# A change to a kernel

A Trainium2 kernel in raw Bass. Each change is traced through the code before it is run; then its result is given, and at the end why.

## The inputs

From the reference program:

~~~python
D_MODEL = 1024
BATCH = 1
SEQ = 512
DEPTH = 2
CHUNK = 64
Q_BLOCK = 128
ATT_HEADS = 8
ATT_HEAD_DIM = 64
ATT_WIDTH = ATT_HEADS * ATT_HEAD_DIM
IDX_HEADS = 8
IDX_HEAD_DIM = 64
TOPK_MAX = 256
POOL_GROUPS = 4
POOL_GROUP_DIM = 64
POOL_WIDTH = POOL_GROUPS * POOL_GROUP_DIM
POOL_WINDOWS = (2, 4, 8, 16)
CONV_WIDTH = 256
CONV_KERNEL = 31
MIX_WIDTH = ATT_WIDTH + POOL_WIDTH + CONV_WIDTH
IN_SIZES = (ATT_WIDTH, ATT_WIDTH, ATT_WIDTH,
            IDX_HEADS * IDX_HEAD_DIM, IDX_HEAD_DIM, IDX_HEADS,
            POOL_WIDTH,
            2 * CONV_WIDTH)
N_IN = sum(IN_SIZES)
N_GROUPS = 4
EXPERTS_PER_GROUP = 4
EXPERT_HIDDEN = 512
TOP_K_EXPERTS = 2
EPS = 1e-6
kernel_name = "hybrid_dsa_pool_conformer_hiermoe"
_drawn_inputs = setup_inputs
def setup_inputs(seed: int = 0) -> dict:
    key = jax.random.key(seed)
    ks = jax.random.split(key, 24)
    f32 = jnp.float32
    n = lambda k, shape: jax.random.normal(k, shape, f32)
    L, D, G, E, H = DEPTH, D_MODEL, N_GROUPS, EXPERTS_PER_GROUP, EXPERT_HIDDEN
    return {
        "x": n(ks[0], (BATCH, SEQ, D)),
        "norm1_g": 1.0 + 0.02 * n(ks[1], (L, D)),
        "w_in": n(ks[2], (L, D, N_IN)) * D ** -0.5,
        "pool_w": n(ks[3], (L, POOL_GROUPS, POOL_GROUP_DIM, POOL_GROUP_DIM)) * POOL_GROUP_DIM ** -0.5,
        "pool_scale": 1.0 + 0.02 * n(ks[4], (L, POOL_WIDTH)),
        "dw_w": n(ks[5], (L, CONV_KERNEL, CONV_WIDTH)) * CONV_KERNEL ** -0.5,
        "dw_b": 0.02 * n(ks[6], (L, CONV_WIDTH)),
        "conv_ln_g": 1.0 + 0.02 * n(ks[7], (L, CONV_WIDTH)),
        "conv_ln_b": 0.02 * n(ks[8], (L, CONV_WIDTH)),
        "pw_w": n(ks[9], (L, CONV_WIDTH, CONV_WIDTH)) * CONV_WIDTH ** -0.5,
        "pw_b": 0.02 * n(ks[10], (L, CONV_WIDTH)),
        "w_out": n(ks[11], (L, MIX_WIDTH, D)) * MIX_WIDTH ** -0.5,
        "norm2_g": 1.0 + 0.02 * n(ks[12], (L, D)),
        "rg_w": n(ks[13], (L, D, G)) * D ** -0.5,
        "rg_b": 0.01 * n(ks[14], (L, G)),
        "re_w": n(ks[15], (L, D, G * E)) * D ** -0.5,
        "re_b": 0.01 * n(ks[16], (L, G * E)),
        "w_gate": n(ks[17], (L, G, E, D, H)) * D ** -0.5,
        "w_up": n(ks[18], (L, G, E, D, H)) * D ** -0.5,
        "w_down": n(ks[19], (L, G, E, H, D)) * H ** -0.5,
        "final_g": 1.0 + 0.02 * n(ks[20], (D,)),
    }
def setup_inputs(seed=0):
    import zlib
    import numpy as np
    out = dict(_drawn_inputs(seed))
    spreads = {}
    factors = {'re_b': 2.879, 'final_g': 2.957}
    for name, (base, spread) in spreads.items():
        noise = np.random.default_rng([zlib.crc32(name.encode()), seed]).standard_normal(out[name].shape)
        drawn = base * np.exp(spread * noise) if base else spread * noise
        out[name] = __import__('jax').numpy.asarray(drawn.astype(out[name].dtype))
    for name, factor in factors.items():
        out[name] = (out[name] * factor).astype(out[name].dtype)
    return out
~~~

## The kernel

This version passes the check below. Parts that the changes do not touch are left out, as marked.

~~~python
from contextlib import ExitStack
import numpy as np
import concourse.bass as bass
from concourse import mybir
F32 = mybir.dt.float32
F32R = mybir.dt.float32r
I32 = mybir.dt.int32
ALU = mybir.AluOpType
ACT = mybir.ActivationFunctionType
AX = mybir.AxisListType.X
P = 128
D = 1024
SEQ = 512
DEPTH = 2
TT = SEQ // P
# ... lines 16 to 22 left out
NG, NE, TOPE = 4, 4, 2
E = NG * NE
HID = 512
EPS = 1e-6
ATT_SCALE = float(HD) ** -0.5
IDX_SCALE = float(HD) ** -0.5 * float(HEADS) ** -0.5
# ... lines 29 to 36 left out
PIECES_MIX = PIECES_IN + 8
PIECES_E = 12
PIECES_L = PIECES_MIX + E * PIECES_E
RAW = 12
SHARE = 4
RING_E = 2 * RAW
DEEP = 16
FIRST = RING_E + DEEP
HOT_AT = 5
RAW_EARLY = 8
FIRST_SLOTS = (*range(RAW_EARLY), *range(RAW, RAW + 6), *range(RAW_EARLY, RAW), *range(RING_E, FIRST), *range(RAW + 6, RING_E))
SPL = 4
G = 32
SG = 2
CAP = SG * G
QC = D // 4
EXTRA = TOPE * SEQ // (CAP + 1)
LAST = 2
STORED = E - LAST
ZERO_ROW = STORED * CAP
SUM_BANK = (2, 4, 6, 0)
Y_BANK = (6, 0)
D_BANK = 0
AHEAD = 4
HI_AHEAD = 1
# ... lines 62 to 67 stand in the diff
PAIRS = HEADS // 2
UNITS = TT * PAIRS
FILL = {1: 15, 2: 12, 3: 6, 4: 4, 5: 6}
HEAD_UNITS = TT * HEADS
TAPS_V = 2 * TAPS
TAPS_QI = (6, 3, 3, 0)
TAPS_KI = (6, 6, 6, 6)
TAPS_FRONT = 57
DOTS = [(2 * j + d, b) for j in range(HEADS // 2) for d, b in ((0, 1), (1, 2), (0, 3), (1, 1), (0, 2), (1, 3))]
DOTS_THREES = {3: 6, 5: 1, 7: 1, 9: 2, 11: 1, 13: 1, 15: 2, 17: 1, 19: 1, 21: 2}
DOTS_SPLIT = (3, 11, 19)
OUT_SPLIT = (2, 5, 8, 13)
OUT_ORDER = (4, 5, 6, 7, 0, 1, 2, 3)
TOPK_ROUND_OF = (13, 14, 15)
VECS = TAPS + 5
V_DWB, V_LNG, V_LNB, V_PWB, V_PSC = range(TAPS, TAPS + 5)
C_ID, C_TRI, C_ONE, C_IOTA = 0, 128, 256, 384
C_REV, C_TOK, C_PW, C_PH = 512, 516, 520, 522
# ... lines 86 to 92 stand in the diff
A_HROW = 0
A_QT, A_KT = 0, 2048
A_V = 4096
A_KI = 6144
A_P = A_KI
A_HPAD = 7168
A_ACC = A_HPAD + 2 * 542
A_SQ = A_ACC + 1024
A_U = A_SQ + 1024
A_UT = A_U + 2 * 528
A_SC = A_UT + 2 * 528
A_MB0 = A_SC + SCORES
A_L = A_MB0 + 128
A_PT = A_L + 1024
A_O = A_PT + 1024
A_N = A_O + 512
def trunk(nc, t, out):
    with ExitStack() as ctx:
        def sb(name, shape, dt=F32):
            return ctx.enter_context(nc.sbuf_tensor(name, shape, dt))
        def sem(name):
            return ctx.enter_context(nc.semaphore(name))
        arena = sb("arena", [P, A_N])
        x = sb("x_sb", [P, TT, D])
        with nc.sbuf_tensor("deep", [P, DEEP, 2, 512], F32) as deep:
            pass
        a_hi = sb("a_hi", [P, DC, SEQ], F32R)
        a_lo = sb("a_lo", [P, DC, SEQ], F32R)
        w_hi = sb("w_hi", [P, SPL, 1024], F32R)
        w_lo = sb("w_lo", [P, SPL, 1024], F32R)
        raw = sb("raw", [P, RAW, 1024])
        gain = sb("gain", [P, D])
        cst = sb("cst", [P, C_N])
        pw = sb("pw", [P, 2, CW])
        pbd = sb("pbd", [P, DEPTH, 2, P])
        rw_flat = sb("rw", [P, DEPTH * DC * 20 + RW_COLS - 20])
        rw = rw_flat[:, 0:DEPTH * DC * 20].rearrange("p (l c n) -> p l c n", l=DEPTH, c=DC)
        first_of = sb("first_of", [P, E])
        rb = sb("rb", [P, DEPTH, 20])
        chan = sb("chan", [P, DEPTH, 2, VECS])
        widx = sb("widx", [P, TT, HEADS])
        top8 = sb("top8", [P, 3, 8])
        stat = sb("stat", [P, 2, HEAD_UNITS])
        lnv = sb("lnv", [P, 3, TT])
        rinv = sb("rinv", [P, HEADS])
        nrm = sb("nrm", [P, 4, TT])
        tab = sb("tab", [P, SG, E], I32)
        tab_over = sb("tab_over", [P, EXTRA], I32)
        tabf = sb("tabf", [P, 2 * E])
        warm = sb("warm", [P, 2 + 2 * DEPTH])
        yidx = sb("yidx", [P, 2, TOPE, TT], I32)
        e2k = sb("e2k", [P, TOPE, TT])
        p2k = sb("p2k", [P, TOPE, TT])
        last = sb("last", [P, LAST, TOPE, TT])
# ... lines 147 to 152 stand in the diff
        gates = sb("gates", [P, TOPE, TT])
        ps = ctx.enter_context(nc.psum_tensor("ps", [P, 8, 512], F32))
# ... lines 155 to 160 stand in the diff
                return v.rearrange("p (a n) -> p a n", a=dims[0])
            return v
        hrow = ar(A_HROW, 4096, TT, D)
        qT, kT = ar(A_QT, 2048, 4, SEQ), ar(A_KT, 2048, 4, SEQ)
        qiT, v_sb = ar(A_V, 2048, 4, SEQ), ar(A_V, 2048, 4, SEQ)
        kiT, wT = ar(A_KI, 512), ar(A_KI + 512, 512)
        hpad = ar(A_HPAD, 1084, 2, 542)
        acc = ar(A_ACC, 1024, 2, SEQ)
        sq = ar(A_SQ, 1024, 2, SEQ)
        u = ar(A_U, 1056, 2, 528)
        ut = ar(A_UT, 1056, 2, 528)
        mask = [arena[:, A_MB0:A_MB0 + P]] + [arena[:, A_SC + SC_AT[b]:A_SC + SC_AT[b] + KEYS[b]] for b in range(1, TT)]
        lsb = ar(A_L, 1024, 2, 512)
        probs = [lsb, ar(A_P, 1024, 2, 512)]
        pTs = [ar(A_PT, 1024, 2, 512), gain[:].rearrange("p (a n) -> p a n", a=2)]
        osb = ar(A_O, 512)
        vrows = ar(A_PT, DEPTH * CW, DEPTH, CW)
        pl = hpad[:, :, 30:542]
        xg = gain[:, 0:CAP * 8]
        xT = [ar(A_V + e * CAP * 8, CAP * 8) for e in range(2)]
        actT = [ar(A_V + 2 * CAP * 8, CAP * 4), pw[:].rearrange("p a n -> p (a n)")[:, 0:CAP * 4]]
        slu = ar(A_O, CAP * 4, SG, P)
        ysb = ar(A_L, CAP * 8)
        xg_over, slu_over, act_over = ar(A_V, D), ar(A_V + 1024, HID), ar(A_V + 1536, HID)
# ... lines 185 to 187 left out
        y_hi = [[a_hi[0:CAP, 2 * x + h, :] for h in range(2)] for x in range(LAST)]
        y_lo = [[a_lo[0:CAP, 2 * x + h, :] for h in range(2)] for x in range(LAST)]
        squares = ar(A_SC, D)
        zeros = ar(A_SC, D)
# ... lines 192 to 195 left out
        ident = cst[:, C_ID:C_ID + P]
        ones = cst[:, C_ONE:C_ONE + P]
        tri = cst[:, C_TRI:C_TRI + P]
# ... lines 199 to 206 left out
        R = {}
        for name, dims in (("lg", (TT, 20)), ("gd", (TT, 4)), ("ge", (TT, 4)), ("ei", (TT, 4)), ("t4", (TT, 4)), ("og", (TT, 4)),
# ... lines 209 to 212 left out
                           ("c2", (TOPE, TT)), ("d2", (TOPE, TT)), ("ex", (E,)), ("cum", (E,)), ("base", (E,)), ("oe", (EXTRA,)), ("count", (E,)),
                           ("hot", (TT * TOPE, 2 * E))):
            n = int(np.prod(dims))
# ... lines 216 to 225 left out
        assert EXTRA * E <= 2 * TOPE * TT * E
        R["cmp"] = arena[:, tm_at:tm_at + EXTRA * E].rearrange("p (j e) -> p j e", j=EXTRA)
        assert at <= A_SC + SCORES, at
        head = sb("head", [P, 2, 16])[:]
# ... lines 230 to 244 left out
        y_zero = sem("y_zero")
# ... lines 246 to 253 left out
        rlog_ready, lgt_set, rtok_ready, exp_in, exp_out, route_set, pos_ready, hot_set, tab_ready, tab_set, ovx_set = (
            sem(n) for n in ("rlog_ready", "lgt_set", "rtok_ready", "exp_in", "exp_out", "route_set", "pos_ready", "hot_set",
                             "tab_ready", "tab_set", "ovx_set"))
        tabf_set = sem("tabf_set")
        h2_stored = sem("h2_stored")
        xg_in = [sem(f"xg_in{s}") for s in range(SG)]
        xt_set, silu_set, mul_set, at_set, y_set, y_stored = (
            sem(n) for n in ("xt_set", "silu_set", "mul_set", "at_set", "y_set", "y_stored"))
# ... lines 262 to 266 left out
        class Over:
            def __init__(self, tag):
# ... lines 269 to 278 left out
                self.y_stored = sem(f"y_stored{tag}")
# ... lines 280 to 283 left out
        slot_of, turn, before = [], [], []
        for n in range(DEPTH * PIECES_L):
            k = n % PIECES_L - PIECES_MIX
            if k < 0:
                slot = k % RAW
            elif k < FIRST:
                slot = FIRST_SLOTS[k]
            else:
                slot = (k - FIRST) % RING_E
            same = [k for k in range(n) if slot_of[k] == slot]
            slot_of.append(slot)
# ... lines 295 to 300 left out
        def at_slot(slot, w=1024):
            if slot >= RING_E:
                return deep[:, slot - RING_E]
            if slot >= RAW:
                return side[slot - RAW]
            return raw[:, slot, 0:w].rearrange("p (a n) -> p a n", a=2)
# ... lines 307 to 320 left out
        def load_over(sp, O, n, sources):
# ... lines 322 to 324 left out
            for b, src in enumerate(sources):
                sp.dma_start(dst[G * b:G * b + G], src.rearrange("a p (h n) -> (a p) h n", h=2)).then_inc(O.raw_in, 16)
# ... lines 327 to 373 left out
        def hidden(e, a):
            return ps[:, gu_bank(e):gu_bank(e) + SG, a * P:(a + 1) * P]
# ... lines 376 to 379 left out
        def _(sp):
            for tt in range(TT):
                sp.dma_start(x[:, tt, :], t["x"][0, tt * P:(tt + 1) * P, :]).then_inc(x_in[tt], 16)
            for l in range(DEPTH):
# ... lines 384 to 393 left out
                def load_expert_pieces(first, behind):
                    for k in range(first, behind):
# ... lines 396 to 415 left out
                sp.wait_ge(ovx_set, l + 1)
                load_expert_pieces(DEEP + RAW + SIDE_ROWS, E * PIECES_E)
                extra = sp.value_load(ovx[0:1, EXTRA:EXTRA + 1], min_val=0, max_val=EXTRA)
                with sp.If(extra > 0):
                    sp.wait_ge(w_used, (l + 1) * PIECES_L)
                    for j in range(EXTRA):
                        e = sp.value_load(ovx[0:1, j:j + 1], min_val=0, max_val=E - 1)
                        for c in range(8):
                            load_over(sp, over[l], j * PIECES_E + c,
                                      [t["w_gu"][bass.ds(e + l * E, 1), 4 * (c % 2) + b, G * (c // 2):G * (c // 2) + G, :] for b in range(4)])
                        for d in range(4):
                            load_over(sp, over[l], j * PIECES_E + 8 + d,
                                      [t["w_dn"][bass.ds(e + l * E, 1), b, G * d:G * d + G, :] for b in range(4)])
                    sp.wait_ge(over[l].w_lo_set, EXTRA * PIECES_E)
# ... lines 430 to 434 left out
        def _(pool):
# ... lines 436 to 441 left out
            pool.dma_start(cst[:], t["shape_constants"]).then_inc(cst_in, 16)
            pool.dma_start(vrows[0:TAPS], t["dw_w"].rearrange("l k c -> k l c")).then_inc(chan_in, 16)
            for row, name in ((V_DWB, "dw_b"), (V_LNG, "conv_ln_g"), (V_LNB, "conv_ln_b"), (V_PWB, "pw_b"), (V_PSC, "pool_scale")):
                pool.dma_start(vrows[row:row + 1], t[name].unsqueeze(0)).then_inc(chan_in, 16)
            for v in (hpad[:, :, 0:30], u[:, :, 0:16], ut[:, :, 0:16], pbd[:]):
                g.memset(v, 0.0).then_inc(pads, 1)
            g.memset(mask[0], 0.0).then_inc(pads, 1)
            pool.wait_ge(pads, 6)
            g.memset(arena[0:CHUNK, A_MB0 + CHUNK:A_MB0 + P], MASKED).then_inc(pads, 1)
            pool.wait_ge(ht_lo, DC)
            pool.dma_start(rb[:, :, 0:NG], t["rg_b"].partition_broadcast(P)).then_inc(tiny_in, 16)
            pool.dma_start(rb[:, :, NG:20], t["re_b"].partition_broadcast(P)).then_inc(tiny_in, 16)
            for l in range(DEPTH):
                pool.dma_start(rw[:, l, :, 0:NG], t["rg_w"][l].rearrange("(c p) n -> p c n", p=P),
                               allow_slow_non_contiguous=True).then_inc(tiny_in, 16)
                pool.dma_start(rw[:, l, :, NG:20], t["re_w"][l].rearrange("(c p) n -> p c n", p=P),
                               allow_slow_non_contiguous=True).then_inc(tiny_in, 16)
                for h in range(2):
                    pool.dma_start(pbd[h * 64:(h + 1) * 64, l, :, h * 64:(h + 1) * 64],
                                   t["pool_w"][l, h::2].rearrange("g c d -> c g d")).then_inc(tiny_in, 16)
            for l in range(DEPTH):
                if l:
                    pool.wait_ge(pw_ready, 2 * l)
                    pool.wait_ge(w_used, l * PIECES_L)
                pool.dma_start(pw[:], t["pw_w"][l].rearrange("(c p) n -> p c n", p=P)).then_inc(pw_in, 16)
# ... lines 467 to 474 stand in the diff
                for tt in range(TT):
                    pool.wait_ge(hrow_set, 4 * k + tt + 1)
                    pool.dma_start(h2d[l][tt * P:(tt + 1) * P, :], hrow[:, tt, :]).then_inc(h2_stored, 16)
                pool.wait_ge(tab_set, 2 * l + 1)
                pool.wait_ge(h2_stored, 16 * TT * (l + 1))
                def gather(e, groups):
                    for s in groups:
                        if l or e:
                            pool.wait_ge(xt_set, SG * (E * l + e - 1) + s + 1)
                        pool.indirect_dma_start(xg[:, s * QC:(s + 1) * QC], None, h2q[l],
                                                bass.IndirectOffsetOnAxis(ap=tab[:, s, e:e + 1], axis=0),
# ... lines 486 to 496 stand in the diff
                store(STORED - 2)
                pool.wait_ge(xt_set, SG * E * (l + 1))
# ... lines 499 to 507 stand in the diff
                        if q == LATE_FREE:
                            pool.wait_ge(w_used, (l + 1) * PIECES_L - 8)
                        pool.indirect_dma_start(late_rows[q], None, yd,
                                                bass.IndirectOffsetOnAxis(ap=yidx[:, 0, k, tt:tt + 1], axis=0)).then_inc(yc_in[tt], 16)
                pool.wait_ge(ovx_set, l + 1)
                extra = pool.value_load(ovx[0:1, EXTRA:EXTRA + 1], min_val=0, max_val=EXTRA)
                with pool.If(extra > 0):
                    pool.wait_ge(late_add, TT * TOPE * (l + 1))
                    pool.wait_ge(over[l].tab_step, TABLES)
                    for j in range(EXTRA):
                        if j:
                            pool.wait_ge(over[l].xt_ready, 2 * j)
                        pool.indirect_dma_start(xg_over, None, h2d[l], bass.IndirectOffsetOnAxis(ap=tab_over[:, j:j + 1], axis=0)
                                                ).then_inc(over[l].xg_in, 16)
                        pool.wait_ge(over[l].y_set, 2 * (j + 1))
                        for h in range(2):
                            pool.dma_start(yd[OVER_ROW + j * P:OVER_ROW + (j + 1) * P, h * 512:(h + 1) * 512], y_over[h]).then_inc(over[l].y_stored, 16)
                    pool.wait_ge(over[l].y_stored, 32 * EXTRA)
                    for k in range(TOPE):
                        if k:
                            pool.wait_ge(over[l].xg_in, 16 * (EXTRA + TT))
                        for tt in range(TT):
                            pool.indirect_dma_start(x[:, tt, :], None, yd, bass.IndirectOffsetOnAxis(ap=yidx[:, 1, k, tt:tt + 1], axis=0),
                                                    compute_op=ALU.add).then_inc(over[l].xg_in, 16)
        @block.tensor
        def _(pe):
# ... lines 534 to 594 left out
            def project(l, g, banks, first=0):
                for q in range(first, DC * len(project_cols(g))):
# ... lines 597 to 628 left out
            def router(l):
                pe.wait_ge(lgt_set, 4 * (l + 1))
                for tt in range(TT):
                    mm = T.matmul(ps[:, 4, tt * 32:tt * 32 + 20], lgT[:, tt * P:(tt + 1) * P], cst[:, C_SEL:C_SEL + 20], start=True, stop=True)
# ... lines 633 to 646 left out
                for s in range(SG):
                    for c in range(4):
                        mm = T.matmul(ps[G * c:G * c + G, 5, s * G:(s + 1) * G], ident[:, s * G:(s + 1) * G], tabf[:], start=True, stop=True)
# ... lines 650 to 652 left out
            def over_tables(l):
                pe.wait_ge(over[l].tab_step, HOTS)
                for q in range(TT * TOPE):
                    mm = T.matmul(ps[:, 3, 0:2 * EXTRA], slot_hot[:, q, :], R["hot"][:, q, 0:2 * EXTRA], start=(q == 0), stop=(q == TT * TOPE - 1))
                mm.then_inc(over[l].tab_step, 1)
            def expert_gu(l, e):
                g = E * l + e
                n = gu_piece(l, e)
                def product(b, s):
                    piece = at_slot(slot_of[n + b])
                    rows = xT[e % 2][:, (b * SG + s) * G:(b * SG + s + 1) * G]
                    for c in range(4):
                        o = ps[G * c:G * c + G, gu_bank(e) + s, 0:QC].rearrange("p (a n) -> p a n", a=2)
                        mm = T.matmul(o, rows, piece[:, :, c * P:(c + 1) * P], start=b == 0, stop=b == 7)
                    return mm
                if e == 0:
                    for s in range(SG):
                        pe.wait_ge(xt_set, SG * g + s + 1)
                        for b in range(8):
# ... lines 672 to 674 left out
                            if s == SG - 1:
                                mm.then_inc(w_used, 1)
                    return
                pe.wait_ge(xt_set, SG * (g + 1))
                if e >= 2:
                    pe.wait_ge(mul_set, g)
                for b in range(8):
                    pe.wait_ge(*landed(n + b))
                    for s in range(SG):
                        mm = product(b, s)
                    mm.then_inc(w_used, 1)
            def expert_down(l, e):
# ... lines 687 to 689 left out
                if e == STORED:
                    pe.wait_ge(put_set, LAST * (l + 1))
                elif e:
                    pe.wait_ge(y_set, STORED * l + min(e, STORED))
                for b in range(4):
                    pe.wait_ge(*landed(n + b))
                    piece = at_slot(slot_of[n + b])
                    if e < STORED:
                        for s in range(SG):
                            act = actT[e % 2][:, (b * SG + s) * G:(b * SG + s + 1) * G]
                            for c in range(4):
                                mm = T.matmul(ps[G * c:G * c + G, D_BANK + s, 0:QC], act,
                                              piece[:, c // 2, c % 2 * QC:(c % 2 + 1) * QC],
                                              start=b == 0, stop=b == 3)
                    else:
                        for h in range(2):
                            mm = T.matmul(ps[0:CAP, Y_BANK[e - STORED] + h, :], actT[e % 2][:, b * CAP:(b + 1) * CAP], piece[:, h, :],
# ... lines 707 to 714 left out
            def last_sums(l, x, tt, done=None):
                start, stop = x == 0, x == LAST - 1
                for h in range(2):
# ... lines 718 to 720 left out
                    put = put_last[x][0:CAP, tt * P:(tt + 1) * P]
# ... lines 722 to 762 left out
            def channel_columns():
                pe.wait_ge(chan_in, 16 * 6)
                for l in range(DEPTH):
                    for h in range(2):
                        mm = T.transpose(ps[:, 4, (2 * l + h) * VECS:(2 * l + h + 1) * VECS],
                                         vrows[0:VECS, l, h * P:(h + 1) * P], cst[0:VECS, C_ID:C_ID + VECS])
                mm.then_inc(chan_t, 1)
            pe.wait_ge(dve_step, 1)
            spin(0, 28, zeros[:, 0:P], zeros[:, 0:P])
            pe.wait_ge(cst_in, 16)
            for l in range(DEPTH):
# ... lines 774 to 781 left out
                for tt in range(TT):
                    mm = T.transpose(ps[:, 3, tt * HEADS:(tt + 1) * HEADS], wT[64:72, tt * P:(tt + 1) * P],
                                     cst[64:72, C_ID + 64:C_ID + 72])
# ... lines 785 to 927 left out
                pe.wait_ge(ovx_set, l + 1)
                extra = pe.value_load(ovx[0:1, EXTRA:EXTRA + 1], min_val=0, max_val=EXTRA)
# ... lines 930 to 942 left out
                with pe.If(extra > 0):
                    over_tables(l)
                    pe.wait_ge(over[l].tab_step, TABLES)
                    for j in range(EXTRA):
# ... lines 947 to 950 left out
                    pe.wait_ge(over[l].y_set, 2 * EXTRA)
        @block.scalar
        def _(sc):
# ... lines 954 to 979 left out
                    root(2)
                    square(3)
                else:
                    for tt in range(3):
                        square(tt)
                        root(tt)
                    for q in range(4):
                        norm_copy(k, 0, q)
                    square(3)
                root(3)
            def norm_copy(k, half, q):
                sc.wait_ge(ht_ready, DC * k + 4 * half + q + 1)
                A.copy(hT[q][:, :, half * HALF:(half + 1) * HALF], ps[:, 4 * half + q, :].rearrange("p (a n) -> p a n", a=2)).then_inc(ht_hi, 1)
            def norm_hi(k, chunks):
                for c in chunks:
                    sc.wait_ge(ht_ready, DC * k + c + 1)
                    g = DC * (k // 2) + c
                    A.activation(a_hi[:, c, :], ps[:, c, :], ACT.Copy, scale=gcol[:, g:g + 1]).then_inc(ht_hi, 1)
            def silu(l, e):
                g = E * l + e
                sc.wait_ge(w_used, gu_piece(l, e) + 8)
                if g:
                    sc.wait_ge(at_set, g)
                A.activation(slu, hidden(e, 0), ACT.Silu).then_inc(silu_set, 1)
# ... lines 1004 to 1010 stand in the diff
                    sc.wait_ge(put_ready, LAST * l + x + 1)
                    A.activation(put_last[x], ps[:, 6 + x, :], ACT.Copy).then_inc(put_set, 1)
            def last_y(l, x):
                sc.wait_ge(w_used, down_piece(l, STORED + x) + 4)
                for h in range(2):
                    A.activation(y_hi[x][h], ps[0:CAP, Y_BANK[x] + h, :], ACT.Copy).then_inc(ylast_hi, 1)
            def over_xt(O, j):
                for h in range(2):
                    sc.wait_ge(O.xt_ready, 2 * j + h + 1)
                    A.activation(a_hi[:, 4 * h:4 * h + 4, 0:P], ps[:, 2 + h, :].rearrange("p (q n) -> p q n", q=4),
                                 ACT.Copy).then_inc(O.xt_hi, 1)
            def over_silu(O, j):
                sc.wait_ge(O.w_used, PIECES_E * j + 8)
                A.activation(slu_over, ps[:, 0, :], ACT.Silu).then_inc(O.silu_set, 1)
            def over_at(O, j):
                sc.wait_ge(O.at_ready, j + 1)
                A.activation(a_hi[:, 0:4, P:2 * P], ps[:, 4, :].rearrange("p (q n) -> p q n", q=4), ACT.Copy).then_inc(O.at_hi, 1)
            def over_y(O, j):
                sc.wait_ge(O.w_used, PIECES_E * j + 12)
                if j:
                    sc.wait_ge(O.y_stored, 32 * j)
                A.activation(y_over[0], ps[:, 5, :], ACT.Copy, scale=gslot_over[:, j:j + 1]).then_inc(O.y_set, 1)
            for l in range(DEPTH):
                n0 = l * PIECES_L
# ... lines 1035 to 1165 left out
                sc.wait_ge(ovx_set, l + 1)
                extra = sc.value_load(ovx[0:1, EXTRA:EXTRA + 1], min_val=0, max_val=EXTRA)
# ... lines 1168 to 1171 left out
                with sc.If(extra > 0):
# ... lines 1173 to 1175 left out
                    for j in range(EXTRA):
# ... lines 1177 to 1184 left out
                    sc.wait_ge(O.w_used, EXTRA * PIECES_E)
# ... lines 1186 to 1191 left out
        def _(ve):
            V = nc.vector
            steps = [0]
            def link(ins):
                steps[0] += 1
                ins.then_inc(dve_step, 1)
                ve.wait_ge(dve_step, steps[0])
# ... lines 1199 to 1268 left out
            def last_choice():
                for x in range(LAST):
                    ins = V.tensor_scalar(last[:, x], e2k[:], float(STORED + x), None, ALU.is_equal)
# ... lines 1272 to 1277 left out
            def last_hot(x):
                for tt in range(TT):
                    ins = V.tensor_scalar(hot_last[x][:, tt, :], cst[:, C_IOTA:C_IOTA + P], lslot[:, x, tt:tt + 1], None, ALU.is_equal)
# ... lines 1281 to 1309 left out
            def pooling(l, part):
                table = cst[:, C_PH:C_PH + 32].rearrange("p (m n) -> p m n", m=2)
# ... lines 1312 to 1323 left out
                if part in (4, 5):
                    m = part - 4
                    for r, s in ((slice(0, 64), ut[0:64, m, 16:528]), (slice(64, 128), pl[64:128, m, :])):
                        ins = V.scalar_tensor_tensor(out=ut[r, m, 16:528], in0=s, scalar=cst[r, C_PW + m:C_PW + m + 1],
# ... lines 1328 to 1331 left out
            def route(l):
                def b4(a):
                    return a.unsqueeze(2).to_broadcast([P, TT, 4])
                rev = cst[:, C_REV:C_REV + 4].unsqueeze(1).to_broadcast([P, TT, 4])
# ... lines 1336 to 1343 left out
                def first_of_largest(d, hot):
                    link(V.scalar_tensor_tensor(out=R["t4"], in0=d, scalar=0.0, in1=rev, op0=ALU.is_ge, op1=ALU.mult))
# ... lines 1346 to 1368 left out
                link(V.tensor_tensor(R["tm"], cst[:, C_IOTA:C_IOTA + E].unsqueeze(1).unsqueeze(1).to_broadcast(by_expert),
                                     R["m12"], ALU.mult))
                link(V.tensor_reduce(R["e2"], R["tm"], AX, ALU.add))
                ve.wait_ge(exp_out, 2 * l + 2)
                link(V.tensor_reduce(R["gs"], R["ge"], AX, ALU.add))
                link(V.scalar_tensor_tensor(out=R["den"], in0=R["fe"], scalar=1.0, in1=R["gs"], op0=ALU.add, op1=ALU.mult))
                link(V.reciprocal(gates[:, 0, :], R["den"]))
                link(V.tensor_tensor(gates[:, 1, :], gates[:, 0, :], R["fe"], ALU.mult))
                hot = R["hot"].rearrange("p (k t) n -> p k t n", k=TOPE)
                V.tensor_tensor(hot[:, :, :, 0:E], R["m12"],
                                cst[:, C_BACK:C_BACK + TT].unsqueeze(1).unsqueeze(3).to_broadcast(by_expert), ALU.mult)
                link(V.tensor_tensor(hot[:, :, :, E:2 * E], R["m12"], gates[:].unsqueeze(3).to_broadcast(by_expert), ALU.mult))
                ve.wait_ge(pos_ready, l + 1)
                here = ps[:, 2, 0:TT * E].rearrange("p (t e) -> p t e", t=TT).unsqueeze(1).to_broadcast(by_expert)
                link(V.tensor_tensor(R["tm"], here, R["m12"], ALU.mult))
                link(V.tensor_reduce(R["p2"], R["tm"], AX, ALU.add))
                slots()
                ve.wait_ge(tab_ready, 2 * l + 1)
                V.tensor_copy(tabf[:], ps[:, 3, 0:2 * E]).then_inc(tabf_set, 1)
                V.tensor_copy(R["count"], ps[:, 2, TT * E:(TT + 1) * E])
                ve.wait_ge(tab_ready, 2 * l + 2)
                here = ps[:, 5, 0:SG * 2 * E].rearrange("p (s n) -> p s n", s=SG)
                V.tensor_scalar(tab[:], here[:, :, 0:E], 4.0, cst[:, C_QUAD:C_QUAD + 1], ALU.mult, ALU.add).then_inc(tab_set, 1)
                V.tensor_copy(gslot[:], here[:, :, E:2 * E]).then_inc(tab_set, 1)
            def slots(done=hot_set):
                for k in range(TOPE):
                    for tt in range(TT):
                        V.tensor_scalar(slot_hot[:, TT * k + tt, :], cst[:, C_IOTA:C_IOTA + P], R["p2"][:, k, tt:tt + 1], None,
# ... lines 1397 to 1402 stand in the diff
                V.scalar_tensor_tensor(out=R["b2"], in0=e2k[:], scalar=float(CAP), in1=p2k[:], op0=ALU.mult, op1=ALU.add)
                V.tensor_scalar(R["c2"], e2k[:], float(STORED), None, ALU.is_lt)
                link(V.tensor_tensor_scan(R["cum"], cst[:, C_ONE:C_ONE + E], R["ex"], 0.0, ALU.mult, ALU.add))
                link(V.scalar_tensor_tensor(out=R["c2"], in0=p2k[:], scalar=float(CAP), in1=R["c2"], op0=ALU.is_lt, op1=ALU.mult))
                V.tensor_tensor(first_of[:], R["cum"], R["ex"], ALU.subtract)
                V.tensor_copy(ovx[:, EXTRA:EXTRA + 1], R["cum"][:, E - 1:E])
                link(V.scalar_tensor_tensor(out=R["c2"], in0=R["b2"], scalar=float(-ZERO_ROW), in1=R["c2"], op0=ALU.add, op1=ALU.mult))
                V.tensor_scalar(yidx[:, 0], R["c2"], float(ZERO_ROW), None, ALU.add)
                link(V.tensor_tensor(R["cmp"], R["cum"].unsqueeze(1).to_broadcast([P, EXTRA, E]),
                                     cst[:, C_IOTA:C_IOTA + EXTRA].unsqueeze(2).to_broadcast([P, EXTRA, E]), ALU.is_le))
                link(V.tensor_reduce(R["oe"], R["cmp"], AX, ALU.add))
                V.tensor_scalar(ovx[:, 0:EXTRA], R["oe"], float(E - 1), None, ALU.min).then_inc(ovx_set, 1)
            def over_rows(l):
                by_expert = [P, TOPE, TT, E]
                O = over[l]
                chain = [TT]
                def step(ins):
                    chain[0] += 1
                    ins.then_inc(O.tab_step, 1)
                    ve.wait_ge(O.tab_step, chain[0])
                V.tensor_scalar(R["v2"], p2k[:], float(CAP), None, ALU.is_ge)
                V.tensor_scalar(R["d2"], e2k[:], float(1 - E), None, ALU.add)
                step(V.tensor_tensor(R["m12"], cst[:, C_IOTA:C_IOTA + E].unsqueeze(1).unsqueeze(1).to_broadcast(by_expert),
                                     e2k[:].unsqueeze(3).to_broadcast(by_expert), ALU.is_equal))
                V.tensor_copy(R["c2"], R["v2"])
                step(V.tensor_tensor(R["tb"], first_of[:].unsqueeze(1).unsqueeze(1).to_broadcast(by_expert), R["m12"], ALU.mult))
                step(V.tensor_reduce(R["b2"], R["tb"], AX, ALU.add))
                for q in range(CAP + P, SEQ, P):
                    step(V.scalar_tensor_tensor(out=R["c2"], in0=p2k[:], scalar=float(q), in1=R["c2"], op0=ALU.is_ge, op1=ALU.add))
                step(V.scalar_tensor_tensor(out=p2k[:], in0=R["c2"], scalar=float(-P), in1=p2k[:], op0=ALU.mult, op1=ALU.add))
                V.scalar_tensor_tensor(out=p2k[:], in0=R["v2"], scalar=float(P - CAP), in1=p2k[:], op0=ALU.mult, op1=ALU.add)
# ... lines 1434 to 1437 left out
                V.tensor_scalar(R["d2"], e2k[:], float(E), None, ALU.is_ge)
                step(V.scalar_tensor_tensor(out=R["b2"], in0=e2k[:], scalar=float(P), in1=p2k[:], op0=ALU.mult, op1=ALU.add))
                step(V.scalar_tensor_tensor(out=R["d2"], in0=R["b2"], scalar=float(OVER_ROW - ZERO_ROW - E * P), in1=R["d2"], op0=ALU.add, op1=ALU.mult))
                V.tensor_scalar(yidx[:, 1], R["d2"], float(ZERO_ROW), None, ALU.add)
                for k in range(TOPE):
                    for tt in range(TT):
                        q = TT * k + tt
                        V.tensor_scalar(slot_hot[:, q, :], cst[:, C_IOTA:C_IOTA + P], p2k[:, k, tt:tt + 1], None, ALU.is_equal)
                        for part, value in enumerate((cst[:, C_TOK + tt:C_TOK + tt + 1], gates[:, k, tt:tt + 1])):
                            ins = V.scalar_tensor_tensor(out=R["hot"][:, q, part * EXTRA:(part + 1) * EXTRA],
                                                         in0=cst[:, C_IOTA + E:C_IOTA + TILES], scalar=e2k[:, k, tt:tt + 1],
                                                         in1=value.to_broadcast([P, EXTRA]), op0=ALU.is_equal, op1=ALU.mult)
                ins.then_inc(O.tab_step, 1)
                ve.wait_ge(O.tab_step, PRODUCTS)
                V.tensor_copy(tab_over[:], ps[:, 3, 0:EXTRA])
                V.tensor_copy(gslot_over[:], ps[:, 3, EXTRA:2 * EXTRA]).then_inc(O.tab_step, 1)
            def rows_t(l, e):
# ... lines 1455 to 1457 left out
                there = xT[e % 2].rearrange("p (b s i) -> p s b i", b=8, s=SG)
                for s in range(SG):
                    ve.wait_ge(xg_in[s], 16 * (g + 1))
                    V.transpose(there[:, s], xg[:, s * QC:(s + 1) * QC].rearrange("p (b i) -> p b i", b=8)).then_inc(xt_set, 1)
            def hidden_t(l, e):
                g = E * l + e
                ve.wait_ge(silu_set, g + 1)
                for s in range(SG):
# ... lines 1466 to 1471 left out
                V.transpose(actT[e % 2].rearrange("p (b s i) -> p s b i", b=4, s=SG),
                            slu.rearrange("p s (b i) -> p s b i", b=4)).then_inc(at_set, 1)
            def last_y(l, x):
                for h in range(2):
                    ve.wait_ge(ylast_hi, 2 * LAST * l + 2 * x + h + 1)
                    V.tensor_tensor(y_lo[x][h], ps[0:CAP, Y_BANK[x] + h, :], y_hi[x][h].bitcast(F32), ALU.subtract).then_inc(ylast_lo, 1)
# ... lines 1478 to 1489 left out
            def over_y(O, j):
                ve.wait_ge(O.w_used, PIECES_E * j + 12)
                if j:
                    ve.wait_ge(O.y_stored, 32 * j)
                V.tensor_scalar(y_over[1], ps[:, 6, :], gslot_over[:, j:j + 1], None, ALU.mult).then_inc(O.y_set, 1)
            link(V.memset(zeros, 0.0))
            for l in range(DEPTH):
# ... lines 1497 to 1513 left out
                def glu(m):
                    ve.wait_ge(sig_set, 2 * l + m + 1)
                    V.tensor_tensor(hpad[:, m, 30:542], ps[:, CONV_BANK[m], :], lsb[:, m, :], ALU.mult).then_inc(glu_set, 1)
                    ve.wait_ge(glu_set, 2 * l + m + 1)
                tap = 0
                glu(0)
                for j, ahead in enumerate(TAPS_QI):
                    for k in range(ahead):
                        conv(l, tap)
                        tap += 1
                    if j == PIECES_GROUP - 1:
                        glu(1)
                    lo(ve, n0 + 4 + j)
                if l == 0:
                    ve.wait_ge(tiny_in, 16 * (2 + 4 * DEPTH))
                    V.memset(rw_flat[:, DEPTH * DC * 20:], 0.0).then_inc(rw_split, 1)
                for j, ahead in enumerate(TAPS_KI):
                    for k in range(ahead):
                        conv(l, tap)
                        tap += 1
                    lo(ve, n0 + 8 + j, 2 * GROUPS[G_KI][1])
                while tap < TAPS_FRONT:
                    if tap == TAPS_FRONT - 8:
                        lo(ve, n0 + 12)
                    conv(l, tap)
# ... lines 1539 to 1545 stand in the diff
                    if v < 3:
                        V.tensor_scalar(mask[b], src, w, None, ALU.mult).then_inc(idx_acc, 1)
                    else:
                        ve.wait_ge(idx_acc, 27 * l + v - 2)
                        V.scalar_tensor_tensor(out=mask[b], in0=src, scalar=w, in1=mask[b],
                                               op0=ALU.mult, op1=ALU.add).then_inc(idx_acc, 1)
                    if v in DOTS_SPLIT:
                        lo(ve, n0 + 13 + DOTS_SPLIT.index(v))
                ve.wait_ge(idx_acc, 27 * l + 24)
                for b in range(1, TT):
                    V.memset(mask[b][0:CHUNK, KEYS[b] - CHUNK:KEYS[b]], NEG_INADM).then_inc(idx_acc, 1)
                ve.wait_ge(idx_acc, 27 * (l + 1))
                def o_lo(b):
                    ve.wait_ge(o_hi_set, TT * l + b + 1)
                    V.tensor_tensor(a_lo[:, 0:4, b * P:(b + 1) * P], osb.rearrange("p (q n) -> p q n", q=4),
                                    a_hi[:, 0:4, b * P:(b + 1) * P].bitcast(F32), ALU.subtract).then_inc(o_lo_set, 1)
                def o_inverse(b):
                    ve.wait_ge(exp_set, HEAD_UNITS * l + HEADS * (b + 1))
                    if b:
                        ve.wait_ge(r_ready, TT * l + b)
                    V.reciprocal(rinv[:], stat[:, 1, HEADS * b:HEADS * (b + 1)]).then_inc(rinv_set, 1)
                def o_scale(b):
                    ve.wait_ge(r_ready, TT * l + b + 1)
                    ve.wait_ge(pv_ready, UNITS * l + PAIRS * (b + 1))
                    link(V.tensor_copy(osb, ps[:, 2, :]))
# ... lines 1571 to 1656 left out
                ve.wait_ge(ovx_set, l + 1)
                extra = ve.value_load(ovx[0:1, EXTRA:EXTRA + 1], min_val=0, max_val=EXTRA)
                with ve.If(extra > 0):
# ... lines 1660 to 1669 left out
                    for j in range(EXTRA):
# ... lines 1671 to 1674 left out
                        over_at(O, j)
                        for k in range(8, 12):
                            over_lo(ve, O, PIECES_E * j + k)
                        over_y(O, j)
                    ve.wait_ge(O.y_set, 2 * EXTRA)
                    V.memset(ps[:].rearrange("p a n -> p (a n)"), 0.0).then_inc(O.y_set, 1)
                    ve.wait_ge(O.y_set, 2 * EXTRA + 1)
                    ve.wait_ge(O.xg_in, 16 * (EXTRA + TT * TOPE))
                with ve.Else():
                    last_y(l, 0)
                    add_late(l, 0)
                    add_late(l, 1)
                    last_y(l, 1)
                    add_late(l, 2)
                    add_late(l, 3)
            norm_rows(2 * DEPTH, lambda tt: add_sum(DEPTH - 1, tt))
_INS = ["x", "norm1_g", "w_in", "pool_w", "pool_scale", "dw_w", "dw_b", "conv_ln_g", "conv_ln_b", "pw_w", "pw_b",
        "w_out", "norm2_g", "rg_w", "rg_b", "re_w", "re_b", "w_gate", "w_up", "w_down", "final_g"]
def shape_constants():
    c = np.zeros((P, C_N), np.float32)
    c[:, C_ID:C_ID + P] = np.eye(P)
    c[:, C_TRI:C_TRI + P] = np.triu(np.ones((P, P)), 1)
    c[:, C_ONE:C_ONE + P] = 1.0
    c[:, C_IOTA:C_IOTA + P] = np.arange(P)
# ... lines 1699 to 1704 stand in the diff
        rows = slice(64 * r, 64 * r + 64)
        c[rows, C_PW + m] = 1.0 / w
        c[rows, C_PH + 16 * m:C_PH + 16 * m + 16] = 1.0 / np.minimum(np.arange(1, 17), w)
    return c
def laid_out(inputs):
    a = {name: np.asarray(inputs[name]) for name in _INS}
    w_in, w_gate, w_up, w_down = (a.pop(name) for name in ("w_in", "w_gate", "w_up", "w_down"))
    a["shape_constants"] = shape_constants()
    for g, (c0, w) in enumerate(GROUPS):
        cols = w_in[:, :, c0:c0 + w].reshape(DEPTH, PIECES_GROUP, 2, P, w)
        a[f"w_in{g}"] = cols.transpose(0, 1, 3, 2, 4).reshape(DEPTH, PIECES_GROUP, P, 2 * w)
    both = np.concatenate([w_gate, w_up], axis=-1).reshape(DEPTH * E, 4, 8, G, 2 * HID)
    a["w_gu"] = both.transpose(0, 2, 1, 3, 4).reshape(DEPTH * E, 8, P, 2 * HID)
    a["w_dn"] = w_down.reshape(DEPTH * E, 4, 4, G, D).transpose(0, 2, 1, 3, 4).reshape(DEPTH * E, 4, P, D)
    return {name: np.ascontiguousarray(v) for name, v in a.items()}
def kernel(**inputs):
    import concourse.bacc as _bacc
    from concourse.bass_utils import run_bass_kernel_spmd as _run
    nc = _bacc.Bacc("TRN2", target_bir_lowering=False, num_devices=1)
    arrays, t = {}, {}
    for name, a in laid_out(inputs).items():
        arrays[f"in_{name}"] = a
        t[name] = nc.dram_tensor(f"in_{name}", a.shape, mybir.dt.from_np(a.dtype), kind="ExternalInput").ap()
    cols = np.ascontiguousarray(np.asarray(inputs["norm1_g"]).reshape(DEPTH, DC, P).transpose(2, 0, 1).reshape(P, DEPTH * DC))
# ... lines 1729 to 1734 left out
~~~

## The check

Each version is built for the chip and then run in the instruction-level simulator with its race detector on. The run must end, and the outputs must be finite and agree with the reference within bounds. A version can fail by a data race, a semaphore race, a deadlock, NaN or inf, wrong values, a read of memory that it has not written, or a refusal by the build. The simulator fills memory that was never written with NaN and refuses most reads of bytes that still belong to an earlier tile. The race detector takes semaphore waits and drains, with what follows from them, as order. Queue order serves between TensorE's matmuls and transposes, except in the row-tile case below; on another engine it does not order a compute instruction's write after an earlier compute instruction's read, whatever the distance. It also counts as data races, when nothing orders them, two engines on one PSUM bank and 32-partition quadrant, reads included; two matmuls from different row tiles of one tiling mode into one bank and quadrant; and two Pool instructions in which different Q7 cores both read or both write the same 16 partitions, the cores being counted from each operand's start partition. A wait on an engine's compute instruction covers its earlier compute instructions. Most reads of SBUF or PSUM bytes last written under another tensor's name are refused, padding included.

## Change 1, to the kernel above

~~~diff
--- before.py
+++ after.py
@@ -62,6 +62,7 @@
 SUM_FREE = ((2, 3, 4, 5, 6, 7), (0, 1))
 TILES = E + EXTRA
 OVER_ROW = ZERO_ROW + P
+ZERO_TILES = -(-(OVER_ROW + EXTRA * P) // P)
 KEYS = [P * (b + 1) for b in range(TT)]
 SC_AT = [None, 0, 256, 640]
 SCORES = 1152
@@ -86,7 +87,8 @@
 C_SEL = C_PH + 32
 C_QUAD = C_SEL + 20
 C_BACK = C_QUAD + 1
-C_N = C_BACK + TT
+C_DST = C_BACK + TT
+C_N = C_DST + SG * E
 RW_COLS = 64
 HOTS, PRODUCTS, TABLES = 18, 19, 20
 HALF = SEQ // 2
@@ -147,6 +149,7 @@
         lpos = sb("lpos", [P, LAST, TOPE, TT])
         lslot = sb("lslot", [P, LAST, TT])
         gslot = sb("gslot", [P, SG, E])
+        ydst = sb("ydst", [P, SG, E], I32)
         gslot_over = sb("gslot_over", [P, EXTRA])
         gcol = sb("gcol", [P, DEPTH * DC])
         ovx = sb("ovx", [P, EXTRA + 1], I32)
@@ -155,6 +158,7 @@
         h2d = [nc.dram_tensor(f"h2_rows{l}", (SEQ, D), F32, kind="Internal").ap() for l in range(DEPTH)]
         h2q = [rows.rearrange("t (q n) -> (t q) n", q=4) for rows in h2d]
         yd = nc.dram_tensor("y_rows", (OVER_ROW + EXTRA * P, D), F32, kind="Internal").ap()
+        ydq = yd.rearrange("r (c n) -> (r c) n", c=4)
         def ar(at, n, *dims):
             v = arena[:, at:at + n]
             if len(dims) == 2:
@@ -467,8 +471,9 @@
                 if l == 0:
                     pool.wait_ge(sig_set, 2)
                     pool.wait_ge(dve_step, 1)
-                    for tile in range(1 + EXTRA):
-                        pool.dma_start(yd[ZERO_ROW + tile * P:ZERO_ROW + (tile + 1) * P, :], zeros).then_inc(y_zero, 16)
+                    for first in range(0, OVER_ROW + EXTRA * P, P):
+                        rows = min(P, OVER_ROW + EXTRA * P - first)
+                        pool.dma_start(yd[first:first + rows, :], zeros[0:rows]).then_inc(y_zero, 16)
                 k = 2 * l + 1
                 pool.wait_ge(pv_ready, UNITS * (l + 1))
                 gain_load(k)
@@ -486,11 +491,14 @@
                                                 bounds_check=4 * SEQ - 1, oob_is_err=False).then_inc(xg_in[s], 16)
                 def store(e):
                     pool.wait_ge(y_set, STORED * l + e + 1)
-                    rows = yd[e * CAP:(e + 1) * CAP, :].rearrange("(s i) (c n) -> c i s n", s=SG, c=4)
-                    for c in range(4):
-                        pool.dma_start(rows[c], ysb[G * c:G * c + G, :].rearrange("i (s n) -> i s n", s=SG)).then_inc(y_stored, 16)
+                    for s in range(SG):
+                        pool.indirect_dma_start(ydq, bass.IndirectOffsetOnAxis(ap=ydst[:, s, e:e + 1], axis=0), ysb[:, s * QC:(s + 1) * QC], None,
+                                                bounds_check=4 * ZERO_ROW - 1, oob_is_err=False).then_inc(y_stored, 16)
                 for e in range(E):
                     gather(e, range(SG - 1))
+                    if e == 4:
+                        pool.wait_ge(ovx_set, l + 1)
+                        pool.wait_ge(y_zero, 16 * ZERO_TILES)
                     if e >= 4:
                         store(e - 4)
                     gather(e, (SG - 1,))
@@ -499,9 +507,7 @@
                 if l == DEPTH - 1:
                     gain_load(k + 1)
                 store(STORED - 1)
-                if l == 0:
-                    pool.wait_ge(y_zero, 16 * (1 + EXTRA))
-                pool.wait_ge(y_stored, 64 * STORED * (l + 1))
+                pool.wait_ge(y_stored, 16 * SG * STORED * (l + 1))
                 for tt in range(TT):
                     for k in range(TOPE):
                         q = TOPE * tt + k
@@ -1004,7 +1010,7 @@
             def y_rows(l, e):
                 sc.wait_ge(w_used, down_piece(l, e) + 4)
                 if l or e:
-                    sc.wait_ge(y_stored, 64 * (STORED * l + e))
+                    sc.wait_ge(y_stored, 16 * SG * (STORED * l + e))
                 A.copy(ysb.rearrange("p (s n) -> p s n", s=SG), ps[:, D_BANK:D_BANK + SG, 0:QC]).then_inc(y_set, 1)
             def put_copies(l):
                 for x in range(LAST):
@@ -1397,6 +1403,10 @@
                                         ALU.is_equal).then_inc(done, 1)
             def extras(l):
                 ve.wait_ge(tab_set, 2 * (l + 1))
+                empty = R["cmp"].rearrange("p j e -> p (j e)")[:, 0:SG * E].rearrange("p (s e) -> p s e", s=SG)
+                here = ps[:, 5, 0:SG * 2 * E].rearrange("p (s n) -> p s n", s=SG)[:, :, 0:E]
+                link(V.tensor_scalar(empty, here, 0.0, float(4 * ZERO_ROW), ALU.is_ge, ALU.mult))
+                V.tensor_tensor(ydst[:], empty, cst[:, C_DST:C_N].rearrange("p (s e) -> p s e", s=SG), ALU.add)
                 link(V.tensor_scalar(R["ex"], R["count"], float(CAP), None, ALU.is_gt))
                 for q in range(CAP + P, SEQ, P):
                     link(V.scalar_tensor_tensor(out=R["ex"], in0=R["count"], scalar=float(q), in1=R["ex"], op0=ALU.is_gt, op1=ALU.add))
@@ -1539,7 +1549,7 @@
                     tap += 1
                 ve.wait_ge(widx_set, l + 1)
                 if l == 0:
-                    ve.wait_ge(y_zero, 16 * (1 + EXTRA))
+                    ve.wait_ge(y_zero, 16 * ZERO_TILES)
                 for v, (h, b) in enumerate(DOTS):
                     ve.wait_ge(relu_set, 24 * l + v + 1)
                     src, w = lsb[:, v % 2, 0:KEYS[b]], widx[:, b, h:h + 1]
@@ -1699,6 +1709,8 @@
     c[:, C_SEL:C_SEL + 20] = np.arange(P)[:, None] % RW_COLS == np.arange(20)
     c[:, C_REV:C_REV + 4] = [4, 3, 2, 1]
     c[:, C_QUAD] = 4 * SEQ + np.arange(P) // G
+    slot = np.arange(SG)[:, None] * G + np.arange(E) * CAP
+    c[:, C_DST:C_N] = (4 * (slot.reshape(1, -1) + (np.arange(P) % G)[:, None]) + (np.arange(P) // G)[:, None])
     c[:, C_BACK:C_BACK + TT] = np.arange(SEQ).reshape(TT, P).T - SEQ
     c[:, C_TOK:C_TOK + TT] = np.arange(SEQ).reshape(TT, P).T
     for m, r, w in ((0, 0, 2), (0, 1, 4), (1, 0, 8), (1, 1, 16)):
~~~

### Trace

1. The hunks in order.
   - `ZERO_TILES` is new.
   - `C_N` grows by `SG * E` = 32 columns (`C_DST`).
   - `ydst` [P,2,16] I32 is new.
   - `ydq` is a quarter-row view of `yd`.
   - The zero fill now covers all of `yd`.
   - `store` becomes two indirect scatters.
   - Pool gets waits on `ovx_set` and `y_zero` at e == 4, and the later `y_zero` wait goes.
   - The `y_stored` totals change from 64 to 32 per expert, on Pool and in ScalarE's `y_rows`.
   - `extras` reads PSUM bank 5 and writes `R["cmp"]` and `ydst`.
   - The `y_zero` wait before the dots takes the new count.
   - The `C_DST` constants are filled.

2. Sizes. EXTRA = 1024 // 65 = 15, ZERO_ROW = 14*64 = 896 and OVER_ROW = 1024. `yd` has 1024 + 1920 = 2944 rows = 23*128, so `ZERO_TILES` = 23. The loop `range(0, 2944, 128)` runs 23 trips, the last with first = 2816 and rows = 128. It adds 23*16 = 368, and both waits ask for 368. Count and wait agree.

3. Constants. C_PH = 522, C_SEL = 554, C_QUAD = 574, C_BACK = 575..578, C_DST = 579..610, C_N = 611. `slot` has shape (2,16) and reshapes to (1,32) in s-major order, matching the `(s e)` view. No later assignment covers 579..610.

4. Does a scatter row match the old store? Partition p = 32c + i gets 4*(64e + 32s + i) + c. Row 4r+c of `ydq` is yd[r, 256c:256c+256].
   - e=0, s=0, p=0 gives 0.
   - e=7, s=1, p=37 (c=1, i=5) gives 4*(448+32+5)+1 = 1941, which is row 485, quarter 1.
   - e=13, s=1, p=127 gives 4*895+3 = 3583, equal to `bounds_check=4 * ZERO_ROW - 1`.

   The source `ysb[:, s*QC:(s+1)*QC]` holds quarter c of row 32s+i. The mapping equals the old rearrangement.

5. Are empty slots marked correctly? The table value is `C_BACK`, token - 512, so an occupied slot holds -512..-1 and an empty one 0. `is_ge 0.0` then `mult 3584` gives 0 or 3584. An empty index is at least 3584, past the bound, and is skipped with `oob_is_err=False`. Bank 5 holds the same table on each quadrant c, because the matmul is repeated for c in 0..3. Values stay below 2^24, so the conversion to I32 is exact.

6. Who reads a skipped row? `yidx[:, 0]` names 64e+p only where e < STORED and p < CAP, an occupied slot; otherwise it names ZERO_ROW. In layer 1 a skipped row keeps layer 0's data and is not indexed. All 2944 rows are written by the fill, so even a check of the whole source finds written bytes.

7. Is the fill ordered before the scatters and gathers? At e == 4 Pool executes `wait_ge(y_zero, 368)` before `store(0)`, and the late gathers follow on Pool. The fill reads `zeros` in the A_SC area, and VectorE waits for 368 before writing `mask[b]` there. The removed layer-0 wait is replaced by an earlier one.

8. Is `ydst` complete when Pool reads it? It is issued before the last instruction of `extras`, which increments `ovx_set`. A wait on an engine's compute instruction covers its earlier compute instructions, so `wait_ge(ovx_set, l + 1)` covers it. For layer 1's rewrite, layer 0's scatters have read it by `y_stored` 448, which Pool waits for before the late gathers that lead to layer 1.

9. Scratch. `empty` is the first 32 of `R["cmp"]`'s 240 columns. Its write is linked before the `ydst` add reads it. The later write of `R["cmp"]` comes after several `link` waits, which cover the add, so write-after-read is closed. Earlier reads of `R["tm"]` are linked in `route`. The extra `link` raises both `steps[0]` and `dve_step`, and the one printed foreign wait asks for 1.

10. Semaphore `y_stored`. Each store gives 2*16 = 32. ScalarE before expert e waits 32*(14l+e): 32 for e=1, 224 for e=7, 448 for l=1, e=0. Pool ends with 448 and 896. Each is the total of all scatters issued until then, since the next store needs `y_set`, raised only after ScalarE's wait. No partial increment can meet a wait early.

11. Does the e == 4 wait deadlock? gather(4, s=0) is issued, then Pool waits for `extras`. SP already waits for `ovx_set` before pieces from 16 + 12 + SIDE_ROWS on. Expert e starts at piece 12e - 4 (expert 0 at piece 0), so `extras` must already run without needing late experts. It would block if VectorE called it after `rows_t(l, 4)`, which needs the s=1 gather behind the wait. The call lies in left-out lines. The early need on SP speaks for a call well before that.

12. Bank 5. `route` read it before `tab_set`; now `extras` reads it after. Can TensorE overwrite it first? Expert 0's products wait for `xt_set`, incremented by `rows_t` on VectorE. If `extras` precedes `rows_t(l, 0)`, that wait covers the read. Were it after, and were `gu_bank(0)` to include 5, that wait would not cover the read. `gu_bank`, the call site and any later spin target are left out. VectorE has a gap while the first gather is in flight, which makes the earlier position natural.

13. Do the two scatters of one store race? Nothing orders s=0 before s=1, and the Trainium skill says two DMAs through one queue are not ordered. Their actual rows are disjoint: 64e..64e+31 against 64e+32..64e+63, and skipped indices write nothing. Indices within one scatter are unique too. By real addresses there is no overlap; only a detector charging the whole of `ydq` to each scatter would object. Successive experts are ordered through `y_stored`, ScalarE and `y_set`.

14. Legality. Indirect DMA from Pool, DRAM destination, SBUF source, [P,1] I32 offsets: legal. VectorE takes one PSUM input into SBUF. Both inputs of the `ydst` add are SBUF from partition 0.

15. Space in bytes per partition. arena 65008, x 16384, a_hi to w_lo 65536 (the `deep` area), raw 49152, gain 4096, cst 2444, pw 2048, pbd 2048 and rw 1456 make 208172. The small tensors shown, with `ydst` 128 and head 128, add about 2656, giving about 210828. Against about 208 KiB about 2,000 bytes remain before padding. Growth is 256 bytes, so it fits on the printed lines.

16. Weighing. Index arithmetic, counts and the fill all close. The riskiest new access is the late read of bank 5 in `extras`, closed by `pe.wait_ge(xt_set, SG * g + s + 1)` if `extras` comes before the first `rows_t`. Next is the pair of unordered scatters, closed by the disjoint rows of `C_DST`. The forecast is a pass, with a data race as the main alternative.

Verdict before the run: it passes the check (chance of passing: 64 in 100).

### Result

The version passed the check.

## Why change 1 passed

A near version failed with a semaphore race:

~~~text
SemaphoreRace: DVE (I-22175) waits for semaphore $160 y_zero >= 256, which can be met by Pool (I-8848) (incremented it to 16), Pool (I-8849) (incremented it to 32), Pool (I-8850) (incremented it to 48), Pool (I-8851) (incremented it to 64), Pool (I-8852) (incremented it to 80), Pool (I-8853) (incremented it to 96), Pool (I-8854) (incremented it to 112), Pool (I-8855) (incremented it to 128), Pool (I-8856) (incremented it to 144), Pool (I-8857) (incremented it to 160), Pool (I-8858) (incremented it to 176), Pool (I-8859) (incremented it to 192), Pool (I-8860) (incremented it to 208), Pool (I-8861) (incremented it to 224), Pool (I-8862) (incremented it to 240), Pool (I-8863) (incremented it to [cut]
~~~

From that version to this one:

~~~diff
--- before.py
+++ after.py
@@ -63,4 +63,5 @@
 TILES = E + EXTRA
 OVER_ROW = ZERO_ROW + P
+ZERO_TILES = -(-(OVER_ROW + EXTRA * P) // P)
 KEYS = [P * (b + 1) for b in range(TT)]
 SC_AT = [None, 0, 256, 640]
@@ -498,5 +499,5 @@
                     if e == 4:
                         pool.wait_ge(ovx_set, l + 1)
-                        pool.wait_ge(y_zero, 16 * -(-(OVER_ROW + EXTRA * P) // P))
+                        pool.wait_ge(y_zero, 16 * ZERO_TILES)
                     if e >= 4:
                         store(e - 4)
@@ -1549,5 +1550,5 @@
                 ve.wait_ge(widx_set, l + 1)
                 if l == 0:
-                    ve.wait_ge(y_zero, 16 * (1 + EXTRA))
+                    ve.wait_ge(y_zero, 16 * ZERO_TILES)
                 for v, (h, b) in enumerate(DOTS):
                     ve.wait_ge(relu_set, 24 * l + v + 1)
~~~

The easiest place to break was the wait that lets VectorE reuse the bytes of `zeros`. The fill loop now issues 2944 / 128 = 23 DMAs from `zeros`, each with `then_inc(y_zero, 16)`, 368 in all. `zeros` is `ar(A_SC, D)`, and `mask[1]` to `mask[3]` lie from `A_SC` on, so the dots overwrite the fill's source. `ve.wait_ge(y_zero, 16 * ZERO_TILES)` asks for 368, the full total, so every fill has finished reading.

The near version kept `16 * (1 + EXTRA)` = 256 there. Its message says `y_zero >= 256` can be met by a run of Pool increments. With 23 DMAs in flight, which nothing orders across engines, 256 names no particular 16 of them. The skill page on DMA states the rule: DMAs sharing a semaphore can fill each other's count, and only the full count shows that all landed. In the old kernel the fill had 1 + 15 = 16 tiles, so 256 was its total. Pool's wait already asked for 368 in both versions.

For the scatters, `C_DST` gives disjoint rows, `ovx_set` covers `ydst`, and each `y_stored` wait equals the total issued so far.

On a chip. No chip run of this version is shown, and a pass in the simulator leaves that open.

The trace in hindsight. The forecast was right. Step 2 decided it: 23 increments of 16 against two waits for 368; step 7 tied the VectorE wait to the reuse of `zeros`. Step 9 is false in "the one printed foreign wait asks for 1": two are printed, `pe.wait_ge(dve_step, 1)` and `pool.wait_ge(dve_step, 1)`; both ask for 1, so its conclusion stands. Steps 11 and 12 rested on the unseen call site of `extras`, and step 12 also on the unseen `gu_bank`. Step 9 also rested on the left-out placement of `R["cmp"]`, and step 15 on unprinted widths. The result settles, for the checker, that there is no deadlock at e == 4, no conflict over bank 5, no objection to the two scatters of one store, and enough space.

To carry over. When a change alters how many DMAs increment a shared semaphore, recount every wait on it on every engine: a wait below the new total no longer shows that the DMAs it counted have finished with their source, unless each increment beyond its count is ordered after the wait or after the increments that it counted.
